# A change to a kernel

A Trainium2 kernel in raw Bass. Each change is traced through the code before it is run; then its result is given, and at the end why.

## The inputs

From the reference program:

~~~python
D_MODEL = 1024
BATCH = 1
SEQ = 1024
DEPTH = 1
EPS = 1e-6
GLA_HEADS = 4
GLA_DK = 48
GLA_DV = 96
GLA_GATE_RANK = 16
GLA_GATE_NORM = 16.0
GLA_CHUNK = 64
DSA_HEADS = 6
DSA_DH = 64
IDX_HEADS = 4
IDX_DIM = 32
TOPK_MAX = 256
QUERY_BLOCK = 128
POOL_GROUPS = 4
POOL_GC = 64
POOL_WINDOWS = (2, 4, 8, 16)
REL_BUCKETS = 32
REL_MAX_DIST = 128
GLA_W = GLA_HEADS * GLA_DV
DSA_W = DSA_HEADS * DSA_DH
POOL_W = POOL_GROUPS * POOL_GC
D_MIX = GLA_W + DSA_W + POOL_W
IN_SIZES = (
    GLA_HEADS * GLA_DK,
    GLA_HEADS * GLA_DK,
    GLA_W,
    GLA_GATE_RANK,
    GLA_W,
    DSA_W,
    DSA_W,
    DSA_W,
    DSA_W,
    IDX_HEADS * IDX_DIM,
    IDX_DIM,
    IDX_HEADS,
    POOL_W,
    POOL_W,
)
IN_COLS = sum(IN_SIZES)
DEPTH_2 = 2
PLE_DIM = 256
N_MIXERS = 2
N_FOX_LAYERS = (DEPTH_2 + 1) // 2
N_DIL_LAYERS = DEPTH_2 // 2
FOX_HEADS = 16
FOX_HEAD_DIM = D_MODEL // FOX_HEADS
FOX_WIDTH = FOX_HEADS * FOX_HEAD_DIM
FOX_IN = 4 * FOX_WIDTH + FOX_HEADS
RMS_EPS = 1e-6
def setup_inputs(seed=0):
    out = dict(first_inputs(seed))
    for name, value in second_inputs(seed + 1).items():
        if name != "x":
            out[name + "_2"] = value
    return out
def setup_inputs(seed=0):
    import zlib
    import numpy as np
    out = dict(_drawn_inputs(seed))
    spreads = {}
    factors = {'gla_gate_b': 4.31,
     'gla_norm_g': 3.595,
     'rel_bias': 8.0,
     'pool_scale': 2.77,
     'fox_norm_2': 8.0,
     'dil_norm_2': 8.0}
    for name, (base, spread) in spreads.items():
        noise = np.random.default_rng([zlib.crc32(name.encode()), seed]).standard_normal(out[name].shape)
        drawn = base * np.exp(spread * noise) if base else spread * noise
        out[name] = __import__('jax').numpy.asarray(drawn.astype(out[name].dtype))
    for name, factor in factors.items():
        out[name] = (out[name] * factor).astype(out[name].dtype)
    return out
~~~

## The kernel

This version passes the check below. Parts that the changes do not touch are left out, as marked.

~~~python
from contextlib import ExitStack
import math
import numpy as np
import concourse.bass as bass
from concourse import mybir
F32 = mybir.dt.float32
F32R = mybir.dt.float32r
BF16 = mybir.dt.bfloat16
I32 = mybir.dt.int32
ALU = mybir.AluOpType
ACT = mybir.ActivationFunctionType
AX = mybir.AxisListType
P = 128
T = 1024
D = 1024
KB = D // P
NT = T // P
EPS = 1e-6
NEG = -1e30
GH, DK, DV, CH = 4, 48, 96, 64
SIZES = (GH * DK, GH * DK, GH * DV, 16, GH * DV, 384, 384, 384, 384, 128, 32, 4, 256, 256)
OFF = [sum(SIZES[:n]) for n in range(len(SIZES))]
(C_GQ, C_GK, C_GV, C_GZ, C_GG, C_DQ, C_DK, C_DV, C_DG, C_QI, C_KI, C_WI, C_PU, C_PG) = OFF
TOPK = 256
IDX_H, IDX_D = 4, 32
DIL_PATTERN = ((128, 1), (512, 4), (2048, 16))
DIL_NB = [min(w // P + 1, NT) for w, _ in DIL_PATTERN]
# ... lines 28 to 75 left out
    first, last = (20 * t) // NT, (20 * (t + 1)) // NT
    units = [(h // 2, h % 2, None) for h in range(first, last)]
    return units[:1], units[1:]
def value_cols(head):
    at, lo, out = head * DV, 0, []
    while lo < DV:
        w = min(DV - lo, P - (at + lo) % P)
        out.append((lo, (at + lo) // P, (at + lo) % P, w))
        lo += w
    return out
# ... lines 86 to 94 left out
    cols = []
# ... lines 96 to 115 left out
def build(nc, a, stop=99):
    ctx = ExitStack()
    with ctx:
# ... lines 119 to 130 left out
        ident = sb("ident", [P, P])
# ... lines 132 to 135 left out
        A_COLS = 21900
        arena = sb("arena", [P, A_COLS])
        proj = [ps("proj0", [P, 512]), ps("proj1", [P, 512])]
        score = ps("score", [P, 2, 1024])
        obanks = [ps("out0", [P, 512]), ps("out1", [P, 512])]
        obank = obanks[0]
# ... lines 142 to 145 left out
        class Area:
            def __init__(self, tensor, at=0, end=A_COLS):
                self.t, self.at, self.end = tensor, at, end
            def take(self, n):
                r = self.t[:, self.at:self.at + n]
                self.at += n
                assert self.at <= self.end, (self.at, self.end)
                return r
# ... lines 154 to 157 left out
        pass_free = [sem("pass_free0"), sem("pass_free1")]
# ... lines 159 to 161 left out
        def wait(eng, s, v):
            if isinstance(v, int) and v <= 0:
                return
            eng.wait_ge(s, v)
# ... lines 166 to 179 left out
        def barrier(eng, k, stay=True):
            eng.drain().then_inc(phase_end, 1)
            if stay:
                eng.wait_ge(phase_end, 3 * k)
        def wview(ap):
            return ap.rearrange("(k p) c -> p k c", p=P)
        w_in = wview(a["w_in"][0])
# ... lines 187 to 193 left out
        F = Area(h_flat, 0, KB * T)
        gq = F.take(2 * T).rearrange("p (g t) -> p g t", g=2)
        gk = F.take(2 * T).rearrange("p (g t) -> p g t", g=2)
        gv = F.take(3 * T).rearrange("p (b t c) -> p b t c", b=3, c=P)
        amask = F.take(P).bitcast(I32)
        intra = F.take(4 * P).rearrange("p (n c) -> p n c", n=4)
        G = Area(arena)
        maskb = G.take(mask_offset(NT) // 2).bitcast(BF16)
        tbias = G.take(6 * 256).rearrange("p (h c) -> p h c", h=6)
        rb31 = G.take(6)
        wi_s = G.take(4 * NT).rearrange("p (t h) -> p t h", h=4)
        gw2 = G.take(2 * P).rearrange("p (g c) -> p g c", g=2)
        gb = G.take(2)
        gnorm = G.take(DV)
        pscale = G.take(2)
        pw = G.take(2 * P).rearrange("p (g c) -> p g c", g=2)
# ... lines 210 to 229 stand in the diff
        def projected(areas, groups):
            def take(n=T):
                return (areas[0] if areas[0].at + n <= areas[0].end else areas[1]).take(n)
            r = {"q": [take() for _ in range(groups)], "k": [take() for _ in range(groups)]}
            r["v"] = [take().rearrange("p (t c) -> p t c", c=P) for _ in range(groups)]
            r["g"] = take()
# ... lines 236 to 240 left out
        DS = Area(arena, mask_offset(NT) // 2 + 6 * 256 + 6)
        FX = Area(arena)
# ... lines 243 to 278 left out
        IX = sems("idx", "sc scfree relu acc top sel bias biast biasd flip")
        GL = sems("gla", "in win keep last diff mmul logit x lsig cum eb q k kdexp kd kdt kdn a am s0 u su o oe "
                         "sq ms root rstd on ot gate y ysent pool pmm py psent z")
# ... lines 282 to 292 left out
        def _(sp):
            def load(n, src, slot, cols=None):
                wait(sp, w_split, n - 1)
                dst = w_raw[:, slot]
                if cols is not None:
                    dst = dst[:, :, cols[0]:cols[1]]
                return sp.dma_start(dst, src)
            def whole(n, src, slot):
                load(n, src, slot).then_inc(w_loaded[slot], 16)
            def col(w, c):
                return w[:, :, c:c + P] if isinstance(c, int) else w[:, :, bass.ds(c, P)]
            n = 0
            whole(0, col(w_in, C_QI), 0)
            for r in range(4):
# ... lines 307 to 315 stand in the diff
                        c = base + (2 * g + u) * DK
                        load(n, w_in[:, :, c:c + DK], n % 2, (64 * u, 64 * u + DK)).then_inc(w_loaded[n % 2], 16)
                    n += 1
            for b in range(3):
                whole(n, col(w_in, C_GV + b * P), n % 2)
                n += 1
            load(n, w_in[:, :, C_GZ:C_GZ + 16], n % 2, (0, 16)).then_inc(w_loaded[n % 2], 16)
# ... lines 323 to 328 stand in the diff
                for b, c in enumerate((C_DQ, C_DK, C_DV, C_DG)):
                    whole(W_DSA + b + it * 4, col(w_in, it * P + c), (W_DSA + b) % 2)
            def out_blocks(w, base):
                with sp.Fori(0, 4) as it:
                    for b in range(2):
                        whole(it * 2 + (base + b), col(w, it * (2 * P) + b * P), (base + b) % 2)
            def ple_blocks(m, base):
                for b in range(2):
                    wait(sp, w_split, base + b - 1)
# ... lines 338 to 342 left out
            if stop > 1:
                n = W_FOXF
                load(n, w_fox[:, :, 4 * D:4 * D + 16], n % 2, (0, 16)).then_inc(w_loaded[n % 2], 16)
                with sp.Fori(0, 8) as it:
                    for b in range(4):
                        whole(it * 4 + (W_FOX + b), col(w_fox, it * P + b * D), (W_FOX + b) % 2)
                out_blocks(w_out[1], W_OUT2)
                ple_blocks(0, W_PLE0)
            if stop > 2:
                with sp.Fori(0, 8) as it:
                    for b in range(10):
                        whole(it * 10 + (W_DIL + b), col(w_dil, it * P + b * D), (W_DIL + b) % 2)
                out_blocks(w_out[2], W_OUT3)
                ple_blocks(1, W_PLE1)
# ... lines 357 to 363 stand in the diff
        @block.gpsimd
        def _(pool):
            def split(n, count, slot, passes):
                pool.wait_ge(w_loaded[slot], count)
                wait(pool, pass_done[1], passes)
                pool.tensor_tensor(w_hi[:, slot], w_raw[:, slot], ones[:, :].unsqueeze(1).broadcast_to([P, KB, P]),
                                   ALU.mult).then_inc(w_hi_done, 1)
                pool.wait_ge(w_hi_done, n + 1)
                pool.tensor_tensor(w_lo[:, slot], w_raw[:, slot], w_hi[:, slot].bitcast(F32),
                                   ALU.subtract).then_inc(w_split, 1)
# ... lines 374 to 399 left out
        def _(pe):
            def half_T(n, c, slot, half, part=None, up=None, fresh=None):
# ... lines 402 to 407 left out
                tok = slice(half * 512, half * 512 + 512)
                for k in ks:
                    if fresh is not None:
                        pe.wait_ge(fresh[0], fresh[1] + k + 1)
                    if up is None:
                        hi, lo = w_hi[:, slot, k], w_lo[:, slot, k]
                    else:
                        hi, lo = (w[:, slot].rearrange("p k c -> p (k c)")[:, k * 512 + up * P:k * 512 + up * P + P]
# ... lines 416 to 418 left out
                    mm = pe.matmul(proj[half][:, :], lo, act_hi[:, k, tok], start=False, stop=(k == kk - 1))
                if ks[-1] == kk - 1:
                    mm.then_inc(pass_done[half], 1)
            def half_N(n, c, slot, half, part=None, width=P):
# ... lines 423 to 427 left out
                for t in ts:
                    tok = slice((half * 4 + t) * P, (half * 4 + t + 1) * P)
                    out = proj[half][:, t * width:(t + 1) * width]
                    for k in range(KB):
                        hi, lo = w_hi[:, slot, k, 0:width], w_lo[:, slot, k, 0:width]
                        pe.matmul(out, act_hi[:, k, tok], hi, start=(k == 0), stop=False)
                        pe.matmul(out, act_hi[:, k, tok], lo, start=False, stop=False)
                        mm = pe.matmul(out, act_lo[:, k, tok], hi, start=False, stop=(k == KB - 1))
                if ts[-1] == 3:
                    mm.then_inc(pass_done[half], 1)
            def pass_T(n, c, slot, up=None, fresh=None):
                for half in range(2):
                    half_T(n, c, slot, half, up=up, fresh=fresh if half == 0 else None)
            def pass_N(n, c, slot, width=P):
                for half in range(2):
                    half_N(n, c, slot, half, width=width)
            def norm_sum(m):
                norm_wait(pe, m, "acc", KB - 1)
                for half in range(2):
                    mm = pe.matmul(score[:, 0, half * 512:half * 512 + 512], ones[:, :],
# ... lines 448 to 450 left out
            for t in range(NT):
# ... lines 452 to 454 left out
                for k in range(KB):
                    mm = pe.transpose(score[:, t % 2, k * P:(k + 1) * P], xnat[:, t % 2, k * P:(k + 1) * P], ident[:, :])
# ... lines 457 to 466 left out
            def idx_scores(i):
                n = (i - 2) * IDX_H
                for h in range(IDX_H):
                    wait(pe, IX["relu"], n + h - 1)
                    for c in range(0, (i + 1) * P, 512):
                        w = min(512, (i + 1) * P - c)
                        mm = pe.matmul(score[:, h % 2, c:c + w], qiT[32 * h:32 * h + 32, i * P:(i + 1) * P],
                                       kiT[32 * h:32 * h + 32, c:c + w], start=True, stop=True,
                                       tile_position=(32 * h, 0))
                    mm.then_inc(IX["sc"], 1)
            pe.wait_ge(IX["bias"], 48)
            pe.matmul(obank[0:6, 0:384], gzT[0:32, 384:390], gzT[0:32, 0:384], start=True, stop=True).then_inc(IX["biast"], 1)
            pe.wait_ge(IX["biasd"], 16 * 7)
            for h in range(6):
                wait(pe, IX["flip"], h + 1)
                mm = pe.matmul(obank[:, 0:256], rel_s[:, 0, 0:P], work[:, 0:256] if h == 0 else
                               (rel_s[:, 0, P * 2:P * 4] if h == 1 else
                                rel_s[:, 0, P * 4:P * 6] if h == 2 else
                                rel_s[:, 0, P * 6:P * 8] if h == 3 else
# ... lines 486 to 536 stand in the diff
                for t in range(NT):
                    mm = pe.transpose(score[:, b % 2, t * P:(t + 1) * P], g_o[:, t, b * P:(b + 1) * P], ident[:, :])
                mm.then_inc(GL["ot"], 1)
            for b in range(2):
                pe.wait_ge(GL["pool"], b + 1)
                pe.wait_ge(GL["y"], 3)
                for half in range(2):
                    mm = pe.matmul(score[:, b, half * 512:half * 512 + 512], pw[:, b],
                                   pa[:, b, half * 512:half * 512 + 512], start=True, stop=True)
                mm.then_inc(GL["pmm"], 1)
            barrier(pe, 4)
            def attention(kind, base, extra):
# ... lines 549 to 559 left out
                def one(p, turn_, follow):
                    Q = sets[kind][turn_]
                    def scores(s, piece):
                        i, hh, segs, _ = steps[s]
                        wait_pass(pe, S["sread"], p, N * pieces, s * pieces + piece)
                        for g, buf, c0, j0, nb, _ in segs:
                            if buf != piece:
                                continue
                            rows = slice(0, P) if kind == "dil" else slice(64 * hh, 64 * hh + 64)
                            c, end = c0, c0 + nb * P
                            while c < end:
                                w = min(512 - c % 512, end - c)
                                k0 = j0 * P + c - c0
                                mm = pe.matmul(score[:, 0, c:c + w], Q["q"][g][rows, i * P:(i + 1) * P],
# ... lines 574 to 581 left out
                    def transposes(s, c):
# ... lines 583 to 585 left out
                        b0, nb = chunks[s][c]
# ... lines 587 to 589 left out
                        for b in range(nb):
                            mm = pe.transpose(score[:, 1, (q % 2) * 512 + b * P:(q % 2) * 512 + (b + 1) * P],
                                              R["p"][s % 2][:, (b0 + b) * P:(b0 + b + 1) * P], ident[:, :])
                        mm.then_inc(S["tdone"], 1)
                    def values(s, c):
# ... lines 595 to 599 left out
                        b0, nb = chunks[s][c]
# ... lines 601 to 702 left out
            for t in range(NT):
                if t >= 2:
                    pe.wait_ge(X["out"], t - 1)
                for k in range(KB):
                    mm = pe.transpose(score[:, t % 2, k * P:(k + 1) * P], hT[:, k, t * P:(t + 1) * P], ident[:, :])
                mm.then_inc(X["tr"], 1)
        @block.scalar
        def _(act):
# ... lines 711 to 723 left out
            def evac(c, dst, scale=1.0, rows=slice(0, P), done=None, width=512):
                for half in range(2):
                    act.wait_ge(pass_done[half], c + 1)
                    ins = act.activation(dst[rows, half * width:(half + 1) * width], proj[half][rows, 0:width],
                                         ACT.Copy, scale=scale)
                    ins.then_inc(pass_free[half], 1)
# ... lines 730 to 744 left out
            act.activation(hT[:, :, (NT - 1) * P:], score[:, (NT - 1) % 2].rearrange("p (k c) -> p k c", c=P),
                           ACT.Copy).then_inc(X["ev"], 1)
            act.wait_ge(X["ev"], NT)
# ... lines 748 to 752 left out
            act.wait_ge(xsent, 16)
            barrier(act, 2)
            act.dma_start(gzT[0:32, 0:384], a["c_bucket"]).then_inc(IX["bias"], 16)
            act.dma_start(gzT[0:32, 384:390], a["rel_bias"]).then_inc(IX["bias"], 16)
            act.dma_start(rel_s[:, 0, 0:P], a["c_flip"]).then_inc(IX["bias"], 16)
            act.dma_start(rb31, a["rel_bias"][31:32, :].broadcast_to([P, 6])).then_inc(GL["in"], 16)
# ... lines 759 to 764 stand in the diff
            act.wait_ge(IX["biast"], 1)
            act.activation(work[0:6, 512:896], obank[0:6, 0:384], ACT.Copy).then_inc(IX["flip"], 1)
            act.wait_ge(IX["flip"], 1)
            act.dma_start(rd, work[0:6, 512:896]).then_inc(IX["biasd"], 16)
            act.wait_ge(IX["biasd"], 16)
            for h in range(6):
# ... lines 771 to 774 left out
                act.dma_start(dst, src).then_inc(IX["biasd"], 16)
            act.wait_ge(GL["in"], 64)
            for h in range(6):
                act.wait_ge(IX["biast"], h + 2)
                act.activation(tbias[:, h], obank[:, 0:256], ACT.Copy).then_inc(IX["flip"], 1)
            def idx_relu(i):
                n = (i - 2) * IDX_H
                for h in range(IDX_H):
                    w = (i + 1) * P
                    act.wait_ge(IX["sc"], n + h + 1)
# ... lines 785 to 827 stand in the diff
            for b in range(3):
                act.activation((gb_x[:, 0], gb_x[:, 1], gb_e[:, 0])[b], gg[:, b], ACT.Sigmoid).then_inc(GL["gate"], 1)
            for b in range(2):
                act.activation(gq[:, b], pg[:, b], ACT.Sigmoid).then_inc(GL["gate"], 1)
            for b in range(3):
                act.wait_ge(GL["y"], b + 1)
                act.dma_start(yd[b * P:(b + 1) * P, :], gg[:, b]).then_inc(GL["ysent"], 16)
            act.dma_start(pcnt, a["c_cnt"].rearrange("b p t -> p b t")).then_inc(GL["psent"], 16)
            for b in range(2):
                act.wait_ge(GL["py"], b + 1)
                act.dma_start(yd[(6 + b) * P:(7 + b) * P, :], pg[:, b]).then_inc(GL["ysent"], 16)
# ... lines 839 to 854 left out
            def attention(kind, base, extra, rows):
# ... lines 856 to 860 left out
                scale = 128 ** -0.5 if kind == "dil" else 0.125
# ... lines 862 to 867 left out
                def projected(p, turn_, units):
                    Q = sets[kind][turn_]
                    dsts = Q["q"] + Q["k"] + [v.rearrange("p t c -> p (t c)") for v in Q["v"]] + [Q["g"]]
                    for b, half, part in units:
# ... lines 872 to 874 left out
                        act.activation(dsts[b][:, half * 512:half * 512 + 512], proj[half][:, :], ACT.Copy,
                                       scale=scale if b < groups else 1.0).then_inc(pass_free[half], 1)
                def store(p):
                    wait_pass(act, S["y"], p, NT, NT)
                    at = p * P + rows
                    act.dma_start(yd[at:at + P, :] if isinstance(p, int) else yd[bass.ds(at, P), :], R["y"])\
                       .then_inc(S["ysent"], 16)
                def one(p, turn_, follow):
                    Q = sets[kind][turn_]
                    def exp(s):
                        width = steps[s][3]
                        wait_pass(act, S["mx"], p, N, s + 1)
                        act.activation(R["p"][s % 2][:, 0:width], R["p"][s % 2][:, 0:width], ACT.Exp,
                                       bias=R["st"][:, s:s + 1], accum_out=R["st"][:, 16 + s:17 + s]).then_inc(S["edone"], 1)
# ... lines 889 to 998 left out
        def _(dve):
            def norm_dve(m, into_parts):
# ... lines 1001 to 1008 left out
                for k in range(KB):
                    if into_parts:
                        if k >= 2:
                            norm_wait(dve, m, "lo", k - 1)
                        dve.scalar_tensor_tensor(ntmp[k % 2], hT[:, k], gains[:, m, k:k + 1], nacc, ALU.mult, ALU.mult)\
                           .then_inc(NORM["scaled"], 1)
                        norm_wait(dve, m, "hi", k + 1)
                        dve.tensor_tensor(act_lo[:, k], ntmp[k % 2], act_hi[:, k].bitcast(F32), ALU.subtract)\
                           .then_inc(NORM["lo"], 1)
                    else:
                        dve.scalar_tensor_tensor(hT[:, k], hT[:, k], gains[:, m, k:k + 1], nacc, ALU.mult, ALU.mult)\
                           .then_inc(NORM["scaled"], 1)
            def split_dve(m, src):
                for k in range(KB):
                    dve.wait_ge(SPLIT["hi"], m * KB + k + 1)
                    dve.tensor_tensor(act_lo[:, k], src[:, k], act_hi[:, k].bitcast(F32), ALU.subtract)\
                       .then_inc(SPLIT["lo"], 1)
            dve.memset(epsc[:, :], EPS).then_inc(eps_set, 1)
# ... lines 1027 to 1032 stand in the diff
            dve.wait_ge(GL["in"], 64)
            for h in range(6):
                dve.tensor_scalar(tbias[:, h], tbias[:, h], rb31[:, h:h + 1], None, ALU.subtract).then_inc(IX["bias"], 1)
            sel = 0
            for i in range(2):
                if i:
                    dve.memset(maskb[:, mask_offset(i):mask_offset(i) + P * i], 0.0).then_inc(IX["sel"], 1)
                    sel += 1
                dve.tensor_copy(maskb[:, mask_offset(i) + P * i:mask_offset(i + 1)], diag[:, :]).then_inc(IX["sel"], 1)
                sel += 1
            top = 0
# ... lines 1044 to 1049 stand in the diff
                        wait(dve, IX["sel"], sel)
                        dve.tensor_scalar(work[:, 0:w], rel_s[:, 0, 0:w], wi_s[:, i, 0:1], None, ALU.mult)\
                           .then_inc(IX["acc"], 1)
                    else:
                        dve.wait_ge(IX["acc"], n + h)
                        dve.scalar_tensor_tensor(work[:, 0:w], rel_s[:, h % 2, 0:w], wi_s[:, i, h:h + 1], work[:, 0:w],
                                                 ALU.mult, ALU.add).then_inc(IX["acc"], 1)
                dve.wait_ge(IX["acc"], n + IDX_H)
                dve.tensor_tensor(work[:, i * P:w], work[:, i * P:w], diag[:, :], ALU.add).then_inc(IX["top"], 1)
                top += 1
                for r in range(TOPK // 8):
                    dve.wait_ge(IX["top"], top)
                    dve.max(top8, work[:, 0:w]).then_inc(IX["top"], 1)
# ... lines 1063 to 1126 stand in the diff
            sq = arena[:, at_tmp:at_tmp + 3 * T]
            dve.tensor_tensor(sq, o_flat, o_flat, ALU.mult).then_inc(g["sq"], 1)
            dve.wait_ge(g["sq"], 1)
            dve.tensor_reduce(g_ms[:, 0:32], sq.rearrange("p (n v) -> p n v", v=DV), AX.X, ALU.add).then_inc(g["ms"], 1)
            dve.wait_ge(g["root"], 1)
            dve.reciprocal(g_ms[:, 32:64], g_ms[:, 0:32]).then_inc(g["rstd"], 1)
            dve.wait_ge(g["rstd"], 1)
            dve.tensor_tensor(o3, o3, g_ms[:, 32:64].unsqueeze(2).broadcast_to([P, 32, DV]), ALU.mult).then_inc(g["on"], 1)
            dve.wait_ge(g["on"], 1)
            dve.tensor_tensor(o3, o3, gnorm.unsqueeze(1).broadcast_to([P, 32, DV]), ALU.mult).then_inc(g["on"], 1)
            es = [gb_x[:, 0], gb_x[:, 1], gb_e[:, 0], gq[:, 0], gq[:, 1]]
            zs = [gg[:, 0], gg[:, 1], gg[:, 2], pg[:, 0], pg[:, 1]]
# ... lines 1139 to 1171 left out
            def attention(kind):
                S, R = AT[kind], fields[kind]
# ... lines 1174 to 1181 left out
                def one(p, turn_, follow):
                    Q = sets[kind][turn_]
                    def rows(s):
# ... lines 1185 to 1306 left out
                dve.scalar_tensor_tensor(crow[0:16], crow[0:16], 0.0, ctmp[0:16], ALU.min, ALU.subtract).then_inc(FC["lsig"], 1)
# ... lines 1308 to 1310 left out
                dve.tensor_tensor_scan(crow[0:16], ctmp[0:16], crow[0:16], 0.0, ALU.mult, ALU.add).then_inc(FC["cum"], 1)
# ... lines 1312 to 1332 left out
_INS = ["x", "norm_g", "w_in", "gla_gate_w2", "gla_gate_b", "gla_norm_g", "rel_bias", "pool_w", "pool_scale", "w_out",
        "final_norm_g", "p_2", "fox_norm_2", "fox_w_in_2", "fox_b_f_2", "fox_w_out_2", "dil_norm_2", "dil_w_in_2",
        "dil_w_out_2", "ple_w_up_2", "ple_w_gate_2", "final_norm_2"]
def kernel(**inputs):
    import concourse.bacc as bacc
    from concourse.bass_utils import run_bass_kernel_spmd
    nc = bacc.Bacc("TRN2", target_bir_lowering=False, num_devices=1)
    arrays, a = {}, {}
    given = {name: np.ascontiguousarray(inputs[name]) for name in _INS}
    given.update(host_constants())
    for name, x in given.items():
        arrays[name + "_dram"] = x
        a[name] = nc.dram_tensor(name + "_dram", x.shape, mybir.dt.from_np(x.dtype), kind="ExternalInput").ap()
    a["out"] = nc.dram_tensor("out_dram", (1, T, D), F32, kind="ExternalOutput").ap()
    build(nc, a)
    r = run_bass_kernel_spmd(nc, [arrays], core_ids=[0])
    return r.results[0]["out_dram"]
~~~

## The check

Each version is built for the chip and then run in the instruction-level simulator with its race detector on. The run must end, and the outputs must be finite and agree with the reference within bounds. A version can fail by a data race, a semaphore race, a deadlock, NaN or inf, wrong values, a read of memory that it has not written, or a refusal by the build. The simulator fills memory that was never written with NaN and refuses most reads of bytes that still belong to an earlier tile.

## Change 1, to the kernel above

~~~diff
--- before.py
+++ after.py
@@ -210,20 +210,22 @@
         state = G.take(2 * 192).rearrange("p (g c) -> p g c", g=2)
         gzT = G.take(T)
         gg = G.take(3 * T).rearrange("p (b t) -> p b t", b=3)
-        pu = G.take(2 * T).rearrange("p (b t) -> p b t", b=2)
-        pg = G.take(2 * T).rearrange("p (b t) -> p b t", b=2)
-        at_tmp = G.at
+        at_idx = G.at
         qiT, kiT = G.take(T), G.take(T)
         rel_s = G.take(2 * T).rearrange("p (n t) -> p n t", n=2)
         work = G.take(T)
         top8 = G.take(8)
-        G2 = Area(arena, at_tmp)
+        at_tmp = G.at
+        G2 = G
         gb_x = G2.take(2 * T).rearrange("p (g t) -> p g t", g=2)
         gb_e = G2.take(2 * T).rearrange("p (g t) -> p g t", g=2)
         g_o = G2.take(3 * T).rearrange("p (t c) -> p t c", c=GH * DV)
         kdN = G2.take(2 * P).rearrange("p (n c) -> p n c", n=2)
         g_ms = G2.take(2 * GH * NT)
         dec = G2.take(2 * NT * 2).rearrange("p (g c) -> p g c", g=2)
+        G4 = Area(arena, at_idx)
+        pu = G4.take(2 * T).rearrange("p (b t) -> p b t", b=2)
+        pg = G4.take(2 * T).rearrange("p (b t) -> p b t", b=2)
         G3 = Area(arena, at_tmp)
         pa, pb = (G3.take(2 * T).rearrange("p (b t) -> p b t", b=2) for _ in range(2))
         pcnt = G3.take(2 * T).rearrange("p (b t) -> p b t", b=2)
@@ -307,9 +309,6 @@
                 load(1, w_in[:, :, C_KI:C_KI + 32], 1, (32 * r, 32 * r + 32)).then_inc(w_loaded[1], 16)
             load(2, w_in[:, :, C_WI:C_WI + 4], 0, (0, 4)).then_inc(w_loaded[0], 16)
             n = 3
-            for c in (C_PU, C_PU + P, C_PG, C_PG + P):
-                whole(n, col(w_in, c), n % 2)
-                n += 1
             for base in (C_GQ, C_GK):
                 for g in range(2):
                     for u in range(2):
@@ -323,6 +322,9 @@
             n += 1
             for b in range(3):
                 whole(n, col(w_in, C_GG + b * P), n % 2)
+                n += 1
+            for c in (C_PU, C_PU + P, C_PG, C_PG + P):
+                whole(n, col(w_in, c), n % 2)
                 n += 1
             assert n == N_FIRST
             with sp.Fori(0, 3) as it:
@@ -357,7 +359,7 @@
         w_total = {0: W_OUT1, 1: W_FOXF, 2: W_DIL}.get(stop, W_ALL)
         pieces = [1] * W_ALL
         pieces[1] = 4
-        for n in range(7, 11):
+        for n in range(3, 7):
             pieces[n] = 2
         def landed(n):
             return 16 * sum(pieces[m] for m in range(n % 2, n + 1, 2))
@@ -486,51 +488,65 @@
                                 rel_s[:, 1, 0:P * 2] if h == 4 else rel_s[:, 1, P * 2:P * 4]), start=True, stop=True)
                 mm.then_inc(IX["biast"], 1)
             pe.wait_ge(IX["flip"], 7)
+            def gla_logits():
+                for half in range(2):
+                    pe.wait_ge(pass_free[half], 11)
+                pe.wait_ge(IX["relu"], 3 * IDX_H)
+                pe.wait_ge(GL["win"], 16 * 8)
+                for g in range(2):
+                    for half in range(2):
+                        mm = pe.matmul(score[:, g, half * 512:half * 512 + 512], gw2[0:16, g],
+                                       gzT[0:16, half * 512:half * 512 + 512], start=True, stop=True)
+                mm.then_inc(GL["logit"], 1)
+            def gla_step(n):
+                t, g = n // 2, n % 2
+                tok = slice(t * P, (t + 1) * P)
+                wait(pe, GL["kdn"], n)
+                pe.transpose(proj[0][:, 0:P], gb_x[:, g, tok], ident[:, :]).then_inc(GL["kdt"], 1)
+                wait(pe, GL["am"], 2 * n)
+                for u in range(2):
+                    if u:
+                        pe.wait_ge(GL["a"], 2 * n + 1)
+                    pe.matmul(proj[1][:, u * P:(u + 1) * P], gk[64 * u:64 * u + DK, g, tok],
+                              gq[64 * u:64 * u + DK, g, tok], start=True, stop=True).then_inc(GL["a"], 1)
+                wait(pe, GL["oe"], n)
+                for c in range(2):
+                    ctok = slice(t * P + c * CH, t * P + (c + 1) * CH)
+                    rows = slice(c * CH, (c + 1) * CH)
+                    pe.wait_ge(GL["su"], 2 + 4 * n + 2 * c)
+                    pe.matmul(obank[rows, 0:192], gq[:, g, ctok], state[:, g], start=True, stop=False,
+                              skip_group_check=True)
+                    pe.wait_ge(GL["kdn"], n + 1)
+                    for hv in range(2):
+                        for lo, b0, o0, w0 in value_cols(2 * g + hv):
+                            mm = pe.matmul(obanks[1][:, hv * DV + lo:hv * DV + lo + w0], kdN[rows, n % 2],
+                                           gv[rows, b0, t, o0:o0 + w0], start=True, stop=True)
+                    mm.then_inc(GL["u"], 1)
+                pe.wait_ge(GL["am"], 2 * n + 2)
+                for hv in range(2):
+                    for lo, b0, o0, w0 in value_cols(2 * g + hv):
+                        mm = pe.matmul(obank[:, hv * DV + lo:hv * DV + lo + w0], intra[:, hv],
+                                       gv[:, b0, t, o0:o0 + w0], start=False, stop=True, skip_group_check=True)
+                mm.then_inc(GL["o"], 1)
             for i in range(2, NT):
+                if i == 5:
+                    pe.wait_ge(GL["x"], 2)
                 idx_scores(i)
-                for n in {2: (3, 4), 3: (5, 6), 4: (7, 8), 5: (9, 10), 6: (11, 12, 13), 7: (14, 15, 16, 17)}[i]:
-                    (pass_N if 11 <= n <= 13 else pass_T)(n, n, n % 2)
+                for n in {2: (3, 4, 5, 6), 3: (7, 8, 9), 4: (10, 11, 12, 13)}.get(i, ()):
+                    (pass_N if 7 <= n <= 9 else pass_T)(n, n, n % 2)
+                if i == 4:
+                    gla_logits()
+                if i == 5:
+                    for half in range(2):
+                        pe.wait_ge(pass_free[half], 14)
+                    pe.wait_ge(GL["k"], 2)
+                if i >= 6:
+                    for n in range(8 * (i - 6), 8 * (i - 5)):
+                        gla_step(n)
+            pe.wait_ge(GL["kdn"], 2 * NT)
+            for n in range(14, 18):
+                pass_T(n, n, n % 2)
             barrier(pe, 3)
-            pe.wait_ge(GL["win"], 16 * 8)
-            for g in range(2):
-                for half in range(2):
-                    mm = pe.matmul(score[:, g, half * 512:half * 512 + 512], gw2[0:16, g],
-                                   gzT[0:16, half * 512:half * 512 + 512], start=True, stop=True)
-            mm.then_inc(GL["logit"], 1)
-            pe.wait_ge(GL["k"], 2)
-            pe.wait_ge(GL["kd"], 2)
-            n = 0
-            for t in range(NT):
-                for g in range(2):
-                    tok = slice(t * P, (t + 1) * P)
-                    wait(pe, GL["kdn"], n)
-                    pe.transpose(proj[0][:, 0:P], gb_x[:, g, tok], ident[:, :]).then_inc(GL["kdt"], 1)
-                    for u in range(2):
-                        wait(pe, GL["am"], 2 * n + u)
-                        pe.matmul(proj[1][:, 0:P] if u == 0 else score[:, 1, 512:512 + P],
-                                  gk[64 * u:64 * u + DK, g, tok], gq[64 * u:64 * u + DK, g, tok],
-                                  start=True, stop=True).then_inc(GL["a"], 1)
-                    out = obank[:, 0:192]
-                    wait(pe, GL["oe"], n)
-                    for c in range(2):
-                        ctok = slice(t * P + c * CH, t * P + (c + 1) * CH)
-                        rows = slice(c * CH, (c + 1) * CH)
-                        pe.wait_ge(GL["su"], 2 + 4 * n + 2 * c)
-                        pe.matmul(obank[rows, 0:192], gq[:, g, ctok], state[:, g], start=True, stop=False,
-                                  skip_group_check=True).then_inc(GL["s0"], 1)
-                        pe.wait_ge(GL["kdn"], n + 1)
-                        for hv in range(2):
-                            for lo, b0, o0, w0 in value_cols(2 * g + hv):
-                                mm = pe.matmul(score[:, 0, hv * DV + lo:hv * DV + lo + w0], kdN[rows, n % 2],
-                                               gv[rows, b0, t, o0:o0 + w0], start=True, stop=True)
-                        mm.then_inc(GL["u"], 1)
-                    for hv in range(2):
-                        pe.wait_ge(GL["am"], 2 * n + hv + 1)
-                        for lo, b0, o0, w0 in value_cols(2 * g + hv):
-                            mm = pe.matmul(obank[:, hv * DV + lo:hv * DV + lo + w0], intra[:, hv],
-                                           gv[:, b0, t, o0:o0 + w0], start=False, stop=True, skip_group_check=True)
-                    mm.then_inc(GL["o"], 1)
-                    n += 1
             pe.wait_ge(GL["on"], 2)
             for b in range(3):
                 wait(pe, GL["y"], b)
@@ -759,6 +775,17 @@
             act.dma_start(gnorm, a["gla_norm_g"].broadcast_to([P, DV])).then_inc(GL["in"], 16)
             act.dma_start(pscale, a["pool_scale"][0].rearrange("(b p) -> p b", p=P), allow_slow_non_contiguous=True).then_inc(GL["in"], 16)
             act.dma_start(amask, a["c_chunk"]).then_inc(GL["in"], 16)
+            act.wait_ge(GL["z"], 3)
+            for half in range(2):
+                act.dma_start(gw2[0:16, :, 64 * half:64 * half + DK],
+                              a["gla_gate_w2"][0].rearrange("r (g u c) -> u r g c", u=2, c=DK)[half]).then_inc(GL["win"], 16)
+                act.dma_start(gb[64 * half:64 * half + DK, :],
+                              a["gla_gate_b"][0].rearrange("(g u c) -> u c g", u=2, c=DK)[half],
+                              allow_slow_non_contiguous=True).then_inc(GL["win"], 16)
+            for n in range(4):
+                rows = slice(64 * (n % 2), 64 * (n % 2) + 64)
+                act.dma_start(pw[rows, n // 2, rows], a["pool_w"][0, n]).then_inc(GL["win"], 16)
+            act.dma_start(g_o.rearrange("p t c -> p (t c)")[:, 0:T], a["c_keep"]).then_inc(GL["keep"], 16)
             evac(0, qiT)
             evac(1, kiT)
             evac(2, wi_s.rearrange("p t h -> p (t h)"), scale=IDX_H ** -0.5, width=16)
@@ -785,43 +812,41 @@
                     wait(act, IX["acc"], n + h - 1)
                     act.activation(rel_s[:, h % 2, 0:w], score[:, h % 2, 0:w], ACT.Relu,
                                    scale=IDX_D ** -0.5).then_inc(IX["relu"], 1)
-            targets = {3: pu[:, 0], 4: pu[:, 1], 5: pg[:, 0], 6: pg[:, 1], 7: gq[:, 0], 8: gq[:, 1], 9: gk[:, 0],
-                       10: gk[:, 1], 11: gv[:, 0].rearrange("p t c -> p (t c)"), 12: gv[:, 1].rearrange("p t c -> p (t c)"),
-                       13: gv[:, 2].rearrange("p t c -> p (t c)"), 14: gzT, 15: gg[:, 0], 16: gg[:, 1], 17: gg[:, 2]}
-            for i in range(2, NT):
-                idx_relu(i)
-                for n in {2: (3, 4), 3: (5, 6), 4: (7, 8), 5: (9, 10), 6: (11, 12, 13), 7: (14, 15, 16, 17)}[i]:
-                    evac(n, targets[n], scale=DK ** -0.5 if n in (7, 8) else 1.0)
-            barrier(act, 3)
-            act.wait_ge(GL["z"], 3)
-            for half in range(2):
-                act.dma_start(gw2[0:16, :, 64 * half:64 * half + DK],
-                              a["gla_gate_w2"][0].rearrange("r (g u c) -> u r g c", u=2, c=DK)[half]).then_inc(GL["win"], 16)
-                act.dma_start(gb[64 * half:64 * half + DK, :],
-                              a["gla_gate_b"][0].rearrange("(g u c) -> u c g", u=2, c=DK)[half], allow_slow_non_contiguous=True).then_inc(GL["win"], 16)
-            for n in range(4):
-                rows = slice(64 * (n % 2), 64 * (n % 2) + 64)
-                act.dma_start(pw[rows, n // 2, rows], a["pool_w"][0, n]).then_inc(GL["win"], 16)
-            act.dma_start(g_o.rearrange("p t c -> p (t c)")[:, 0:T], a["c_keep"]).then_inc(GL["keep"], 16)
-            act.wait_ge(GL["x"], 2)
-            act.activation(gb_e, gb_x, ACT.Abs).then_inc(GL["lsig"], 1)
-            act.wait_ge(GL["lsig"], 1)
-            act.activation(gb_e, gb_e, ACT.Exp, scale=-1.0).then_inc(GL["lsig"], 1)
-            act.wait_ge(GL["lsig"], 2)
-            act.activation(gb_e, gb_e, ACT.Ln, bias=1.0).then_inc(GL["lsig"], 1)
-            act.wait_ge(GL["cum"], 2)
-            act.activation(gb_e, gb_x, ACT.Exp, scale=1.0 / 16).then_inc(GL["eb"], 1)
-            act.wait_ge(GL["q"], 3)
-            act.activation(gb_e, gb_x, ACT.Exp, scale=-1.0 / 16).then_inc(GL["eb"], 1)
-            act.wait_ge(GL["diff"], 2)
-            act.activation(gb_x, gb_x, ACT.Exp, scale=1.0 / 16).then_inc(GL["kdexp"], 1)
-            for n in range(2 * NT):
+            targets = {3: gq[:, 0], 4: gq[:, 1], 5: gk[:, 0], 6: gk[:, 1], 7: gv[:, 0].rearrange("p t c -> p (t c)"),
+                       8: gv[:, 1].rearrange("p t c -> p (t c)"), 9: gv[:, 2].rearrange("p t c -> p (t c)"), 10: gzT,
+                       11: gg[:, 0], 12: gg[:, 1], 13: gg[:, 2], 14: pu[:, 0], 15: pu[:, 1], 16: pg[:, 0], 17: pg[:, 1]}
+            def gate_sums():
+                act.wait_ge(GL["x"], 2)
+                act.activation(gb_e, gb_x, ACT.Abs).then_inc(GL["lsig"], 1)
+                act.wait_ge(GL["lsig"], 1)
+                act.activation(gb_e, gb_e, ACT.Exp, scale=-1.0).then_inc(GL["lsig"], 1)
+                act.wait_ge(GL["lsig"], 2)
+                act.activation(gb_e, gb_e, ACT.Ln, bias=1.0).then_inc(GL["lsig"], 1)
+                act.wait_ge(GL["cum"], 2)
+                act.activation(gb_e, gb_x, ACT.Exp, scale=1.0 / 16).then_inc(GL["eb"], 1)
+                act.wait_ge(GL["q"], 3)
+                act.activation(gb_e, gb_x, ACT.Exp, scale=-1.0 / 16).then_inc(GL["eb"], 1)
+                act.wait_ge(GL["diff"], 2)
+                act.activation(gb_x, gb_x, ACT.Exp, scale=1.0 / 16).then_inc(GL["kdexp"], 1)
+            def gla_step(n):
                 act.wait_ge(GL["kdt"], n + 1)
                 wait(act, GL["u"], 2 * (n - 1))
                 act.activation(kdN[:, n % 2], proj[0][:, 0:P], ACT.Copy).then_inc(GL["kdn"], 1)
                 act.wait_ge(GL["o"], n + 1)
                 t, g = n // 2, n % 2
                 act.activation(g_o[:, t, g * 192:(g + 1) * 192], obank[:, 0:192], ACT.Copy).then_inc(GL["oe"], 1)
+            for i in range(2, NT):
+                idx_relu(i)
+                for n in {2: (3, 4, 5, 6), 3: (7, 8, 9), 4: (10, 11, 12, 13)}.get(i, ()):
+                    evac(n, targets[n], scale=DK ** -0.5 if n in (3, 4) else 1.0)
+                if i == 5:
+                    gate_sums()
+                if i >= 6:
+                    for n in range(8 * (i - 6), 8 * (i - 5)):
+                        gla_step(n)
+            for n in range(14, 18):
+                evac(n, targets[n])
+            barrier(act, 3)
             act.wait_ge(GL["ms"], 1)
             act.activation(g_ms[:, 0:32], g_ms[:, 0:32], ACT.Sqrt, bias=epsc[:, 0:1], scale=1.0 / DV).then_inc(GL["root"], 1)
             act.wait_ge(GL["on"], 2)
@@ -1027,6 +1052,68 @@
             barrier(dve, 1)
             norm_dve(0, True)
             barrier(dve, 2)
+            g = GL
+            for pad in (gw2, gb, pw):
+                dve.memset(pad, 0.0).then_inc(GL["z"], 1)
+            dve.memset(state, 0.0).then_inc(g["su"], 1)
+            dve.memset(intra, 0.0).then_inc(g["su"], 1)
+            def gate_logits():
+                for b in range(2):
+                    dve.tensor_scalar(gb_x[:, b], score[:, b], gb[:, b:b + 1], None, ALU.add).then_inc(g["x"], 1)
+            def gate_sums():
+                dve.wait_ge(g["lsig"], 3)
+                for b in range(2):
+                    dve.scalar_tensor_tensor(gb_x[:, b], gb_x[:, b], 0.0, gb_e[:, b], ALU.min, ALU.subtract)\
+                       .then_inc(g["lsig"], 1)
+                dve.wait_ge(g["lsig"], 5)
+                dve.wait_ge(g["keep"], 16)
+                for b in range(2):
+                    dve.tensor_tensor_scan(gb_x[:, b], g_o.rearrange("p t c -> p (t c)")[:, 0:T], gb_x[:, b], 0.0,
+                                           ALU.mult, ALU.add).then_inc(g["cum"], 1)
+            def decayed_queries():
+                dve.wait_ge(g["eb"], 1)
+                for b in range(2):
+                    dve.tensor_tensor(gq[:, b], gq[:, b], gb_e[:, b], ALU.mult).then_inc(g["q"], 1)
+                dve.tensor_copy(dec, gb_e.rearrange("p g (c j) -> p g c j", j=CH)[:, :, :, CH - 1]).then_inc(g["q"], 1)
+                dve.wait_ge(g["cum"], 2)
+                for b in range(2):
+                    dve.tensor_copy(g_ms[:, b * 16:b * 16 + 16],
+                                    gb_x[:, b].rearrange("p (c j) -> p c j", j=CH)[:, :, CH - 1]).then_inc(g["last"], 1)
+            def to_chunk_end():
+                dve.wait_ge(g["last"], 2)
+                dve.wait_ge(g["eb"], 2)
+                for b in range(2):
+                    x3 = gb_x[:, b].rearrange("p (c j) -> p c j", j=CH)
+                    dve.tensor_tensor(x3, g_ms[:, b * 16:b * 16 + 16].unsqueeze(2).broadcast_to([P, 16, CH]), x3,
+                                      ALU.subtract).then_inc(g["diff"], 1)
+            def decayed_keys():
+                dve.wait_ge(g["kdexp"], 1)
+                for b in range(2):
+                    dve.tensor_tensor(gb_x[:, b], gb_x[:, b], gk[:, b], ALU.mult).then_inc(g["kd"], 1)
+                dve.wait_ge(g["kd"], 2)
+                for b in range(2):
+                    dve.tensor_tensor(gk[:, b], gk[:, b], gb_e[:, b], ALU.mult).then_inc(g["k"], 1)
+            def gla_chunk(n, c):
+                t, b = n // 2, n % 2
+                if c == 0:
+                    for u in range(2):
+                        dve.wait_ge(g["a"], 2 * n + 2)
+                        wait(dve, g["o"], n)
+                        dve.wait_ge(g["su"], 2)
+                        dve.copy_predicated(intra[:, u], amask, proj[1][:, u * P:(u + 1) * P]).then_inc(g["am"], 1)
+                dve.wait_ge(g["u"], 2 * n + c + 1)
+                dve.wait_ge(g["su"], 2 + 4 * n + 2 * c)
+                for u in range(2):
+                    rows, cols = slice(64 * u, 64 * u + DK), slice(u * DV, (u + 1) * DV)
+                    dve.scalar_tensor_tensor(state[rows, b, cols], state[rows, b, cols],
+                                             dec[rows, b, 2 * t + c:2 * t + c + 1], obanks[1][rows, cols],
+                                             ALU.mult, ALU.add).then_inc(g["su"], 1)
+            def beside(i, r):
+                if i == 5 and r in (4, 10, 14, 18):
+                    {4: gate_sums, 10: decayed_queries, 14: to_chunk_end, 18: decayed_keys}[r]()
+                if i >= 6 and r % 2:
+                    j = 16 * (i - 6) + r // 2
+                    gla_chunk(j // 2, j % 2)
             dve.wait_ge(pass_free[0], 3)
             dve.wait_ge(pass_free[1], 3)
             dve.wait_ge(IX["flip"], 7)
@@ -1044,6 +1131,9 @@
             for i in range(2, NT):
                 n = (i - 2) * IDX_H
                 w = (i + 1) * P
+                if i == 5:
+                    dve.wait_ge(g["logit"], 1)
+                    gate_logits()
                 for h in range(IDX_H):
                     dve.wait_ge(IX["relu"], n + h + 1)
                     if h == 0:
@@ -1063,64 +1153,12 @@
                     dve.wait_ge(IX["top"], top + 1)
                     dve.match_replace(work[:, 0:w], top8, work[:, 0:w], -3e38).then_inc(IX["top"], 1)
                     top += 2
+                    beside(i, r)
                 dve.wait_ge(IX["top"], top)
                 dve.tensor_scalar(maskb[:, mask_offset(i):mask_offset(i + 1)], work[:, 0:w], -2e38, NEG,
                                   ALU.is_gt, ALU.mult).then_inc(IX["sel"], 1)
                 sel += 1
-            for pad in (gw2, gb, pw):
-                dve.memset(pad, 0.0).then_inc(GL["z"], 1)
             barrier(dve, 3)
-            g = GL
-            dve.memset(state, 0.0).then_inc(g["su"], 1)
-            dve.memset(intra, 0.0).then_inc(g["su"], 1)
-            dve.wait_ge(g["win"], 16 * 8)
-            dve.wait_ge(g["logit"], 1)
-            for b in range(2):
-                dve.tensor_scalar(gb_x[:, b], score[:, b], gb[:, b:b + 1], None, ALU.add).then_inc(g["x"], 1)
-            dve.wait_ge(g["lsig"], 3)
-            for b in range(2):
-                dve.scalar_tensor_tensor(gb_x[:, b], gb_x[:, b], 0.0, gb_e[:, b], ALU.min, ALU.subtract).then_inc(g["lsig"], 1)
-            dve.wait_ge(g["lsig"], 5)
-            dve.wait_ge(g["keep"], 16)
-            for b in range(2):
-                dve.tensor_tensor_scan(gb_x[:, b], g_o.rearrange("p t c -> p (t c)")[:, 0:T], gb_x[:, b], 0.0,
-                                       ALU.mult, ALU.add).then_inc(g["cum"], 1)
-            dve.wait_ge(g["eb"], 1)
-            for b in range(2):
-                dve.tensor_tensor(gq[:, b], gq[:, b], gb_e[:, b], ALU.mult).then_inc(g["q"], 1)
-            dve.tensor_copy(dec, gb_e.rearrange("p g (c j) -> p g c j", j=CH)[:, :, :, CH - 1]).then_inc(g["q"], 1)
-            dve.wait_ge(g["cum"], 2)
-            for b in range(2):
-                dve.tensor_copy(g_ms[:, b * 16:b * 16 + 16], gb_x[:, b].rearrange("p (c j) -> p c j", j=CH)[:, :, CH - 1])\
-                   .then_inc(g["last"], 1)
-            dve.wait_ge(g["last"], 2)
-            dve.wait_ge(g["eb"], 2)
-            for b in range(2):
-                x3 = gb_x[:, b].rearrange("p (c j) -> p c j", j=CH)
-                dve.tensor_tensor(x3, g_ms[:, b * 16:b * 16 + 16].unsqueeze(2).broadcast_to([P, 16, CH]), x3,
-                                  ALU.subtract).then_inc(g["diff"], 1)
-            dve.wait_ge(g["kdexp"], 1)
-            for b in range(2):
-                dve.tensor_tensor(gb_x[:, b], gb_x[:, b], gk[:, b], ALU.mult).then_inc(g["kd"], 1)
-            dve.wait_ge(g["kd"], 2)
-            for b in range(2):
-                dve.tensor_tensor(gk[:, b], gk[:, b], gb_e[:, b], ALU.mult).then_inc(g["k"], 1)
-            dve.wait_ge(g["su"], 2)
-            for n in range(2 * NT):
-                t, b = n // 2, n % 2
-                for u in range(2):
-                    dve.wait_ge(g["a"], 2 * n + u + 1)
-                    wait(dve, g["o"], n)
-                    dve.copy_predicated(intra[:, u], amask, proj[1][:, 0:P] if u == 0 else score[:, 1, 512:512 + P])\
-                       .then_inc(g["am"], 1)
-                for c in range(2):
-                    dve.wait_ge(g["u"], 2 * n + c + 1)
-                    dve.wait_ge(g["su"], 2 + 4 * n + 2 * c)
-                    for u in range(2):
-                        rows, cols = slice(64 * u, 64 * u + DK), slice(u * DV, (u + 1) * DV)
-                        dve.scalar_tensor_tensor(state[rows, b, cols], state[rows, b, cols],
-                                                 dec[rows, b, 2 * t + c:2 * t + c + 1], score[rows, 0, cols],
-                                                 ALU.mult, ALU.add).then_inc(g["su"], 1)
             dve.wait_ge(g["oe"], 2 * NT)
             o_flat = g_o.rearrange("p t c -> p (t c)")
             o3 = o_flat.rearrange("p (n v) -> p n v", v=DV)
~~~

### Trace

1. The hunks in order:
- Layout: `qiT, kiT, rel_s, work, top8` come before `at_tmp`. `G2 = G`, and `pu, pg` alias the index buffers through `G4`.
- SP: the pu/pg weights move from blocks 3-6 to 14-17, and `pieces` two-part blocks are now 3-6.
- PE: `gla_logits` goes after i=4 and `gla_step` into i=6,7. Products move to `proj[1]` columns 0:256, state updates to `obanks[1]`, and `s0` increments go.
- ACT: the `win`/`keep` DMAs come early, targets are renumbered, and gate sums and steps sit in the index loop.
- DVE: memsets come early, with `beside(i, r)` inside the top-k loop.

2. Space. With mask_offset(8)=4608, maskb takes 2304 columns, then tbias 1536, rb31 6, wi_s 32, gw2 256, gb 2, gnorm 96, pscale 2, pw 256, state 384, gzT 1024, gg 3072, so `at_idx`=8970. The offset formula is left out; the triangular form fits `P * i` plus one diagonal block. qiT/kiT end at 11018, rel_s at 13066, work at 14090, top8 at 14098=`at_tmp`. gb_x ends at 16146, gb_e 18194, g_o 21266, kdN 21522, g_ms 21586, dec 21618. The limit is 21900 columns, 282 columns (1128 bytes) above. G4 spans 8970..13066, exactly the old pu/pg addresses. G3 keeps its old relation to gb_x, gb_e and g_o, so pcnt over g_o is unchanged. It fits.

3. Do pu/pg overwrite live index data? `evac(14..17)` writes qiT, kiT, rel_s. ACT reaches it after `gla_step(15)`, which waited `GL["o"]` 16. PE had finished idx_scores(7) before that. DVE's last rel_s read is in the i=7 head loop, completed by `dve.wait_ge(IX["acc"], n + IDX_H)`, and o=16 needs am=32, which DVE issues later. The chain orders both. `work` is outside the alias.

4. Weight numbering. Loads: 3,4 GQ; 5,6 GK; 7-9 GV; 10 GZ; 11-13 GG; 14-17 PU/PG, ending at 18 as before. Targets, scale `n in (3, 4)`, pass_N 7..9 and `range(3, 7)` all agree. Is any weight column unwritten, now that full blocks no longer precede the 48-wide ones? Slot 1 got four 32-wide pieces in n=1 covering 128; slot 0 got whole block n=0. Columns 48:64 and 112:128 are stale but finite. In gq they meet zero state rows: `memset(state, 0.0)`, with updates only on `64 * u` plus DK. The a-products slice 48 rows. kdN's padding columns give update rows nobody reads. gw2 and gb padding is zero, so exp stays finite there. Harmless.

5. Early setup. DVE memsets gw2, gb, pw (z=3), state and intra (su=2) after barrier 2. ACT waits z 3, then starts eight win DMAs and keep. intra and amask lie in h_flat; the hT save was waited by `act.wait_ge(xsent, 16)` before barrier 2. DVE does not wait on ACT before z, so no cycle forms. The g_o region at 18194 has no index user.

6. Logits. After passes 10-13, PE waits pass_free 11 (evac 10, gzT), relu 12 (all three tiles i=2..4) and win 128. The score banks are free. DVE at i=5 waits logit 1, reads score and bumps x to 2; PE holds idx_scores(5) on `pe.wait_ge(GL["x"], 2)`. No ACT/DVE collision: ACT's next score read follows sc from idx_scores(5). gb's DMA is covered through PE's win wait.

7. Gate chain at i=5. ACT runs idx_relu(5), then Abs, Exp, Ln (lsig 3). DVE r=4: lsig to 5, scan, cum 2. ACT eb 1. DVE r=10: q 3, last 2. ACT eb 2 overwrites gb_e only after q 3. DVE r=14: waits eb 2, diff 2. ACT kdexp. DVE r=18: kd 2, k 2. r runs 0..31, so all four fire. gq and gk evacuations reach DVE through logit, which PE issued after pass_free 11. Is the dropped kd wait in PE a loss? DVE itself waits kd 2 before the k instructions, so k 2 carries it. The first g_o write by ACT follows cum 2, hence the keep reads.

8. Steps, PSUM. PE waits pass_free 14 on both halves and k 2 before step 0.
- n=0: transpose to proj[0]; a for u=0 (row tile 0) then, after a≥1, u=1 (row tile 64), both in bank proj[1]. The PSUM page warns that different row tiles in one bank collide; the a wait separates them. The second start clears bits, not data, and nothing accumulates there. DVE waits a 2n+2 for both before reading.
- `obanks[1]`: c=0 uses row tile 0, c=1 row tile 64. c=1 waits su≥4, which DVE gives after reading c=0. Step 1 waits su≥6.
- Middle, n=7: kdt 8, am≥14, oe≥7, su≥30 then 32, o=8.
- Last, n=15: su≥62 then 64, am 32, o 16.

obank accumulation: rows c start with K=128, occupying different quadrants, and intra adds with start=False after both, in PE order.

9. DVE's chunk schedule. i=6, r=1,3,..,31 gives j=0..15, n=0..7; i=7 gives 16..31. For c=0 it waits a, o≥n, su≥2, and writes intra; o≥n closes PE's previous intra reads. For c=1 it waits u 2n+2 and su 4+4n. Does PE read state before the overwrite? The obank matmul precedes the u increment in program order, and matmuls complete in that order, so removed `s0` loses nothing. The update takes only one PSUM input, as before.

10. Deadlock at the seam i=6 to 7. PE finishes step 7 needing am 16 (DVE j=14) and su 32 from the same chunk; u 16 lets j=15 finish. ACT finishes on o 8, then idx_relu(7). PE idx_scores(7) waits relu≥19, already past 20 for h=0. DVE enters i=7 heads with those ready. No engine waits on a later instruction of another.

11. kdN slot reuse: at n, ACT waits u 2(n-1), the end of step n-2. proj[0] reuse waits kdn n. Passes 14-17: kdn 16 frees proj[0], am 32 frees proj[1], and pass_free 14 is already met. ACT evacuates them in its tail loop, then barrier 3.

12. After barrier 3, sq covers gb_x and half of gb_e, whose readers are drained; DVE waits oe 16 before g_o. top8 sees only top-k instructions, guarded by `IX["top"]`. The later pool and yd lines left out use unchanged pu/pg addresses.

13. Forecast: no fault is found. The riskiest new access is the shared proj[1] bank from two row tiles, closed by `pe.wait_ge(GL["a"], 2 * n + 1)`; next is pu/pg over rel_s, closed by the o/am chain. The version should pass; residual risk sits in left-out lines.

Verdict before the run: it passes the check (chance of passing: 83 in 100).

### Result

The version passed the check.

## Why change 1 passed

A near version failed with a data race:

~~~text
PsumBankConflict: PSUM bank conflict (core 0): PE WRITE(proj1) and the earlier PE WRITE(proj1) both use PSUM bank 1, partitions 0-31, and nothing orders them: the earlier instruction is PE instruction #1359 and engine PE is only synchronized with PE instructions through #1353. PSUM collision: two Tensor Engine matmuls from different row tiles (stationary operands at SBUF partitions 0 and 64, tiling mode 64x128) write the same PSUM bank quadrant (partitions 0-127 and 0-127) without ordering. The PE array runs different row tiles of one tiling mode concurrently; on trn2 this is NRT error 1004 (PSUM_COLLISION) at 4 or more fp32 columns per matmul and silently wrong sums at 1-2 columns.
[cut]
~~~

From that version to this one:

~~~diff
--- before.py
+++ after.py
@@ -506,7 +506,8 @@
                 wait(pe, GL["am"], 2 * n)
                 for u in range(2):
-                    mm = pe.matmul(proj[1][:, u * P:(u + 1) * P], gk[64 * u:64 * u + DK, g, tok],
-                                   gq[64 * u:64 * u + DK, g, tok], start=True, stop=True)
-                mm.then_inc(GL["a"], 1)
+                    if u:
+                        pe.wait_ge(GL["a"], 2 * n + 1)
+                    pe.matmul(proj[1][:, u * P:(u + 1) * P], gk[64 * u:64 * u + DK, g, tok],
+                              gq[64 * u:64 * u + DK, g, tok], start=True, stop=True).then_inc(GL["a"], 1)
                 wait(pe, GL["oe"], n)
                 for c in range(2):
@@ -1097,5 +1098,5 @@
                 if c == 0:
                     for u in range(2):
-                        dve.wait_ge(g["a"], n + 1)
+                        dve.wait_ge(g["a"], 2 * n + 2)
                         wait(dve, g["o"], n)
                         dve.wait_ge(g["su"], 2)
@@ -1382,5 +1383,5 @@
         a[name] = nc.dram_tensor(name + "_dram", x.shape, mybir.dt.from_np(x.dtype), kind="ExternalInput").ap()
     a["out"] = nc.dram_tensor("out_dram", (1, T, D), F32, kind="ExternalOutput").ap()
-    build(nc, a, 1)
+    build(nc, a)
     r = run_bass_kernel_spmd(nc, [arrays], core_ids=[0])
     return r.results[0]["out_dram"]
~~~

The easiest place to break is the new home of the u=1 product. Before the change the two products went to different banks, `proj[1][:, 0:P] if u == 0 else score[:, 1, 512:512 + P]`. Now both go to `proj[1][:, u * P:(u + 1) * P]`, from stationary operands `gk[64 * u:64 * u + DK, g, tok]` that start at partition 0 and then 64. Those are different row tiles writing one bank.

The message states the deciding rule, and the skill's PSUM page agrees: different row tiles of one tiling mode may run at once and must not write one bank quadrant unordered. Disjoint columns do not help.

The line that keeps it right is `pe.wait_ge(GL["a"], 2 * n + 1)`, with an increment on each product. The near version had one increment after both products and no wait between them. Its message names two PE writes to proj1 from stationary operands at SBUF partitions 0 and 64, with the earlier one, #1359, beyond what PE is synchronized with (#1353).

The reader's count follows, `dve.wait_ge(g["a"], 2 * n + 2)`. The next step's u=0 product is held by `wait(pe, GL["am"], 2 * n)`, which DVE reaches only after both products. In `obanks[1]` the two row tiles are separated by the `su` waits. The simulator passed; a chip run is not run.

The trace in hindsight. Step 8 decided it: it named the two row tiles in proj[1], cited the collision rule, and closed it with the wait that the near version lacks.

Step 10 has two slips. "already past 20": after `idx_relu(6)` the relu count is exactly 20, and it meets the wait for 19. "DVE enters i=7 heads with those ready": DVE's first wait there is relu 21, which `idx_relu(7)` gives only after the first head of `idx_scores(7)`. The absence of a cycle still holds.

The space sum recounts to 21618 of 21900 columns. The pass settles, for the simulator, the aliasing of pu/pg over the index buffers and the seam between i=6 and i=7. The form of `mask_offset`, the waits inside the pass functions and the later users of pu/pg rested on left-out lines.

To carry over. When a change packs matmul outputs that had separate PSUM banks into one bank, compare the stationary operands' start partitions; if they are different row tiles of one tiling mode writing one bank quadrant, look for a wait or an explicit drain between the writes, and recount every wait on a semaphore whose increments per step changed.
